# Regrouping of the fused scale, mask and softmax matmul kernel from half-height to quarter-height row blocks, with new mask tiles, buffer counts and loop order

A Trainium2 kernel in Tile, reviewed for correctness before it was run.

## The reference

~~~python
import numpy as np
def setup_inputs():
    batch, m, k, n = 16, 512, 512, 512
    return {
        "x": np.random.randn(batch, m, k).astype(np.float32),
        "weight": np.random.randn(k, n).astype(np.float32),
        "scale": np.float32(0.125),
        "mask": (np.triu(np.ones((m, n))) == 0).astype(np.float32),
    }
def reference(x: np.ndarray, weight: np.ndarray, scale: float,
              mask: np.ndarray) -> np.ndarray:
    y = scale * np.matmul(x, weight)
    y = np.where(mask == 1, y, -1e9)
    y_max = np.max(y, axis=-1, keepdims=True)
    y_exp = np.exp(y - y_max)
    return (y_exp / np.sum(y_exp, axis=-1, keepdims=True)).astype(np.float32)
import numpy as _np_drawn
_drawn = setup_inputs
def setup_inputs():
    _np_drawn.random.seed(199779177)
    return _drawn()
~~~

## The kernel before

This version passed the check below.

~~~python
from contextlib import ExitStack
import concourse.bass as bass
import concourse.tile as tile
from concourse import bass_utils, mybir
from concourse.masks import make_identity
from concourse._compat import with_exitstack
FP32 = mybir.dt.float32
BF16 = mybir.dt.bfloat16
AF = mybir.ActivationFunctionType
ALU = mybir.AluOpType
MASK_NEG = -512.0
P = 128
X_BUFS = 5
OUT_BUFS = 4
@with_exitstack
def kernel_body(
    ctx: ExitStack,
    tc: tile.TileContext,
    x: bass.AP,
    weight: bass.AP,
    scale: float,
    mask: bass.AP,
    out: bass.AP,
):
    nc = tc.nc
    B, M, K = x.shape
    K2, N = weight.shape
    assert K == K2 and N == 512 and K == 512 and M == 512 and B % 4 == 0
    KT = K // P
    E = 4
    S = 8
    T = 4
    HP = P // 2
    HB = 2 * P
    G = B // 2
    U = 2 * G
    const = ctx.enter_context(tc.tile_pool(name="const", bufs=1))
    x_pool = ctx.enter_context(tc.tile_pool(name="xf", bufs=X_BUFS))
    xb_pool = ctx.enter_context(tc.tile_pool(name="xb", bufs=2))
    xt_pool = ctx.enter_context(tc.tile_pool(name="xt", bufs=2))
    sum_pool = ctx.enter_context(tc.tile_pool(name="sums", bufs=4))
    psum_t = ctx.enter_context(tc.tile_pool(name="psum_t", bufs=4, space=bass.MemoryType.PSUM))
    psum_y = ctx.enter_context(tc.tile_pool(name="psum_y", bufs=4, space=bass.MemoryType.PSUM))
    x_r = x.rearrange("(c e) (h p t) k -> c h p e (t k)", e=E, h=2, t=S)
    out_r = out.rearrange("(c e) (h p t) n -> c h p e (t n)", e=E, h=2, t=S)
    ident_bf = const.tile([P, P], BF16, name="ident_bf")
    w_f32 = const.tile([P, KT, N], FP32, name="w_f32")
    w_bf = const.tile([P, KT, N], BF16, name="w_bf")
    spread = const.tile([P, S // 2, P], BF16, name="spread")
    zeros = const.tile([P, N], BF16, name="zeros")
    band = const.tile([P, 2, 2, HB], BF16, name="band")
    ots = [const.tile([P, S, N], FP32, name=f"ot{i}") for i in range(OUT_BUFS)]
    st_x, st_xb, st_pt, st_xt, st_sum = {}, {}, {}, {}, {}
    seq = tc.keep_in_program_order
    def slots(u):
        return slice(T * (u % 2), T * (u % 2) + T)
    def load(g, part=slice(0, S)):
        if g not in st_x:
            st_x[g] = x_pool.tile([P, S, K], FP32, name="xf")
        run = slice(part.start * K, part.stop * K)
        seq(nc.sync.dma_start(st_x[g].rearrange("p t k -> p (t k)")[:, run], x_r[g // 2, g % 2][:, :, run]))
    def cast(u):
        xb = xb_pool.tile([P, T, K], BF16, name="xb")
        seq(nc.vector.tensor_copy(xb, st_x[u // 2][:, slots(u)]))
        st_xb[u] = xb
    def transpose(u):
        xb = st_xb.pop(u)
        st_pt[u] = [psum_t.tile([P, 2, T, P], BF16, name="pt") for _ in range(2)]
        for kt in range(KT):
            for t in range(T):
                seq(
                    nc.tensor.transpose(
                        st_pt[u][kt // 2][:, kt % 2, t],
                        xb[:, t].rearrange("p (k kt) -> p kt k", kt=KT)[:, kt],
                        ident_bf,
                    )
                )
    def evict(u):
        xt = xt_pool.tile([P, KT, T, P], BF16, name="xt")
        pt = st_pt.pop(u)
        seq(nc.vector.tensor_copy(xt[:, 0:2], pt[0]))
        seq(nc.scalar.copy(xt[:, 2:4], pt[1]))
        st_xt[u] = xt
    def multiply(u):
        h = u // 2 % 2
        NC = (h + 1) * HB
        xt = st_xt.pop(u)
        ot = ots[u // 2 % OUT_BUFS][:, slots(u)]
        rsum = sum_pool.tile([P, T], FP32, name="rsum")
        for t in range(T):
            py = psum_y.tile([P, N], FP32, name="py")
            for kt in range(KT):
                seq(
                    nc.tensor.matmul(
                        py[:, :NC],
                        lhsT=xt[:, kt, t],
                        rhs=w_bf[:, kt, :NC],
                        start=(kt == 0),
                        stop=(kt == KT - 1),
                    )
                )
            seq(
                nc.tensor.matmul(
                    py[:, h * HB : NC],
                    lhsT=spread[:, (slots(u).start + t) // 2],
                    rhs=band[:, h, t % 2],
                    start=False,
                    stop=True,
                    skip_group_check=True,
                )
            )
            seq(
                nc.scalar.activation(
                    out=ot[:, t, :NC],
                    in_=py[:, :NC],
                    func=AF.Exp,
                    bias=0.0,
                    scale=float(scale),
                    accum_out=rsum[:, t : t + 1],
                )
            )
        st_sum[u] = rsum
    def normalise(u):
        ot = ots[u // 2 % OUT_BUFS][:, slots(u)]
        NC = (u // 2 % 2 + 1) * HB
        rinv = sum_pool.tile([P, T], FP32, name="rinv")
        seq(nc.vector.reciprocal(rinv, st_sum.pop(u)))
        for t in range(T):
            seq(nc.vector.tensor_scalar_mul(ot[:, t, :NC], ot[:, t, :NC], rinv[:, t : t + 1]))
        if u % 4 == 0:
            seq(nc.gpsimd.memset(ot[0:E, 0, :HB], 1.0 / N))
    def store(g, part=slice(0, S)):
        ot = ots[g % OUT_BUFS]
        run = slice(part.start * N, part.stop * N)
        seq(nc.sync.dma_start(out_r[g // 2, g % 2][:, :, run], ot.rearrange("p t n -> p (t n)")[:, run]))
    load(0, slots(0))
    seq(nc.sync.dma_start(w_f32, weight.rearrange("(p kt) n -> p kt n", kt=KT)))
    RUN = N + HB
    mask_f32 = ots[OUT_BUFS - 1].rearrange("p t n -> p (t n)")[:, : 2 * RUN].rearrange(
        "p (h c) -> p h c", h=2
    )
    seq(
        nc.sync.dma_start(
            mask_f32,
            bass.AP(
                tensor=mask.tensor,
                offset=mask.offset,
                ap=[[2 * N, P], [HB * (N + 1), 2], [1, RUN]],
            ),
        )
    )
    load(0, slots(1))
    for g in range(1, X_BUFS):
        load(g)
    nc.vector.memset(zeros, 0.0)
    def spin(n):
        idle = psum_y.tile([P, N], FP32, name="py")
        for _ in range(n):
            seq(nc.tensor.matmul(idle, lhsT=zeros[:, :P], rhs=zeros, start=True, stop=True))
    spin(12)
    make_identity(nc, ident_bf)
    for i in range(0, OUT_BUFS, 2):
        nc.vector.memset(ots[i][:, :, HB:], 0.0)
        nc.gpsimd.memset(ots[i][0:E, 0, HB:], 1.0 / N)
    for e in range(E):
        seq(
            nc.scalar.copy(
                spread.rearrange("q j (p e) -> q j p e", e=E)[:, :, :, e],
                ident_bf.rearrange("q (p j) -> q j p", j=S // 2),
            )
        )
    cast(0)
    transpose(0)
    spin(12)
    evict(0)
    seq(nc.vector.tensor_copy(w_bf[:, 0:2], w_f32[:, 0:2]))
    seq(nc.scalar.copy(w_bf[:, 2:4], w_f32[:, 2:4]))
    for i in range(2):
        seq(
            nc.vector.tensor_scalar(
                out=band[:, :, i],
                in0=mask_f32[:, :, i * N : i * N + HB],
                scalar1=-MASK_NEG,
                scalar2=MASK_NEG,
                op0=ALU.mult,
                op1=ALU.add,
            )
        )
    cast(1)
    for u in range(U + 1):
        if u < 2:
            multiply(u)
        if u + 1 < U:
            transpose(u + 1)
        if u + 2 < U:
            cast(u + 2)
        if u + 1 < U:
            evict(u + 1)
        if 2 <= u < U:
            multiply(u)
        if u >= 1:
            normalise(u - 1)
            g, second = divmod(u - 1, 2)
            if g in (0, G - 1):
                store(g, slots(u - 1))
            elif second:
                store(g)
            if second and g + X_BUFS < G:
                load(g + X_BUFS)
_INS = ['x', 'weight', 'scale', 'mask']
_OUTS = [((16, 512, 512), 'float32')]
_NUMBERS = {'scale': 0.125}
def kernel(**inputs):
    import numpy as _np
    import concourse.bacc as _bacc
    import concourse.tile as _tile
    from concourse import mybir as _mybir
    from concourse.bass_utils import run_bass_kernel_spmd as _run
    nc = _bacc.Bacc("TRN2", target_bir_lowering=False, num_devices=1)
    arrays, args = {}, []
    for name in _INS:
        if name in _NUMBERS:
            args.append(_NUMBERS[name])
            continue
        a = _np.ascontiguousarray(inputs[name])
        if a.dtype.kind in "iu":
            a = a.astype(_np.int64)
        arrays[f"in_{name}_dram"] = a
        args.append(nc.dram_tensor(f"in_{name}_dram", a.shape, _mybir.dt.from_np(a.dtype), kind="ExternalInput").ap())
    for i, (shape, dtype) in enumerate(_OUTS):
        dt = _mybir.dt.from_np(_np.dtype(dtype))
        args.append(nc.dram_tensor(f"out_{i}_dram", shape, dt, kind="ExternalOutput").ap())
    with _tile.TileContext(nc) as tc:
        kernel_body(tc, *args)
    r = _run(nc, [arrays], core_ids=[0])
    got = tuple(r.results[0][f"out_{i}_dram"] for i in range(len(_OUTS)))
    return got[0]
~~~

## The change

The kernel computes a causal-masked softmax of scale * (x @ weight), skipping columns that the mask always removes. The change processes rows in quarters of 128 instead of halves of 256, so each group computes only `(q + 1) * P` columns and only one 128x128 diagonal block needs the mask added through the tensor engine. Groups shrink to four row slots, the widest quarter runs first, and x and output get eight smaller buffers each. Evictions now run ahead of the multiply in each trip after the first, with three buffers for the cast and transposed tiles.

~~~diff
--- before.py
+++ after.py
@@ -9,10 +9,11 @@
 AF = mybir.ActivationFunctionType
 ALU = mybir.AluOpType
 MASK_NEG = -512.0
 P = 128
-X_BUFS = 5
-OUT_BUFS = 4
+S = 4
+T = 4
+X_BUFS = 8
 @with_exitstack
 def kernel_body(
     ctx: ExitStack,
     tc: tile.TileContext,
@@ -24,45 +25,50 @@
 ):
     nc = tc.nc
     B, M, K = x.shape
     K2, N = weight.shape
-    assert K == K2 and N == 512 and K == 512 and M == 512 and B % 4 == 0
+    assert K == K2 and N == 512 and K == 512 and M == 512 and B % S == 0
     KT = K // P
-    E = 4
-    S = 8
-    T = 4
-    HP = P // 2
-    HB = 2 * P
-    G = B // 2
-    U = 2 * G
+    E = S
+    Q = M // P
+    R = S // T
+    OUT_BUFS = 8 * T // S
+    G = B // E * Q
+    U = G * R
     const = ctx.enter_context(tc.tile_pool(name="const", bufs=1))
     x_pool = ctx.enter_context(tc.tile_pool(name="xf", bufs=X_BUFS))
-    xb_pool = ctx.enter_context(tc.tile_pool(name="xb", bufs=2))
-    xt_pool = ctx.enter_context(tc.tile_pool(name="xt", bufs=2))
+    xb_pool = ctx.enter_context(tc.tile_pool(name="xb", bufs=3))
+    xt_pool = ctx.enter_context(tc.tile_pool(name="xt", bufs=3))
     sum_pool = ctx.enter_context(tc.tile_pool(name="sums", bufs=4))
     psum_t = ctx.enter_context(tc.tile_pool(name="psum_t", bufs=4, space=bass.MemoryType.PSUM))
     psum_y = ctx.enter_context(tc.tile_pool(name="psum_y", bufs=4, space=bass.MemoryType.PSUM))
-    x_r = x.rearrange("(c e) (h p t) k -> c h p e (t k)", e=E, h=2, t=S)
-    out_r = out.rearrange("(c e) (h p t) n -> c h p e (t n)", e=E, h=2, t=S)
+    x_r = x.rearrange("(c e) (q p t) k -> c q p e (t k)", e=E, q=Q, t=S)
+    out_r = out.rearrange("(c e) (q p t) n -> c q p e (t n)", e=E, q=Q, t=S)
     ident_bf = const.tile([P, P], BF16, name="ident_bf")
     w_f32 = const.tile([P, KT, N], FP32, name="w_f32")
     w_bf = const.tile([P, KT, N], BF16, name="w_bf")
-    spread = const.tile([P, S // 2, P], BF16, name="spread")
+    diag_f32 = const.tile([P, Q, P], FP32, name="diag_f32")
+    diag_bf = const.tile([P, Q, P], BF16, name="diag_bf")
+    spread = const.tile([P, S, P], BF16, name="spread")
     zeros = const.tile([P, N], BF16, name="zeros")
-    band = const.tile([P, 2, 2, HB], BF16, name="band")
     ots = [const.tile([P, S, N], FP32, name=f"ot{i}") for i in range(OUT_BUFS)]
     st_x, st_xb, st_pt, st_xt, st_sum = {}, {}, {}, {}, {}
     seq = tc.keep_in_program_order
+    def quarter(g):
+        return Q - 1 - g % Q
     def slots(u):
-        return slice(T * (u % 2), T * (u % 2) + T)
+        return slice(T * (u % R), T * (u % R) + T)
     def load(g, part=slice(0, S)):
         if g not in st_x:
             st_x[g] = x_pool.tile([P, S, K], FP32, name="xf")
         run = slice(part.start * K, part.stop * K)
-        seq(nc.sync.dma_start(st_x[g].rearrange("p t k -> p (t k)")[:, run], x_r[g // 2, g % 2][:, :, run]))
+        seq(nc.sync.dma_start(st_x[g].rearrange("p t k -> p (t k)")[:, run], x_r[g // Q, quarter(g)][:, :, run]))
+    def load_mask(q):
+        r = slice(q * P, (q + 1) * P)
+        seq(nc.sync.dma_start(diag_f32[:, q], mask[r, r]))
     def cast(u):
         xb = xb_pool.tile([P, T, K], BF16, name="xb")
-        seq(nc.vector.tensor_copy(xb, st_x[u // 2][:, slots(u)]))
+        seq(nc.vector.tensor_copy(xb, st_x[u // R][:, slots(u)]))
         st_xb[u] = xb
     def transpose(u):
         xb = st_xb.pop(u)
         st_pt[u] = [psum_t.tile([P, 2, T, P], BF16, name="pt") for _ in range(2)]
@@ -80,13 +86,24 @@
         pt = st_pt.pop(u)
         seq(nc.vector.tensor_copy(xt[:, 0:2], pt[0]))
         seq(nc.scalar.copy(xt[:, 2:4], pt[1]))
         st_xt[u] = xt
+    def mask_to_bf(q):
+        seq(
+            nc.vector.tensor_scalar(
+                out=diag_bf[:, q],
+                in0=diag_f32[:, q],
+                scalar1=-MASK_NEG,
+                scalar2=MASK_NEG,
+                op0=ALU.mult,
+                op1=ALU.add,
+            )
+        )
     def multiply(u):
-        h = u // 2 % 2
-        NC = (h + 1) * HB
+        q = quarter(u // R)
+        NC = (q + 1) * P
         xt = st_xt.pop(u)
-        ot = ots[u // 2 % OUT_BUFS][:, slots(u)]
+        ot = ots[u // R % OUT_BUFS][:, slots(u)]
         rsum = sum_pool.tile([P, T], FP32, name="rsum")
         for t in range(T):
             py = psum_y.tile([P, N], FP32, name="py")
             for kt in range(KT):
@@ -100,11 +117,11 @@
                     )
                 )
             seq(
                 nc.tensor.matmul(
-                    py[:, h * HB : NC],
-                    lhsT=spread[:, (slots(u).start + t) // 2],
-                    rhs=band[:, h, t % 2],
+                    py[:, q * P : NC],
+                    lhsT=spread[:, slots(u)][:, t],
+                    rhs=diag_bf[:, q],
                     start=False,
                     stop=True,
                     skip_group_check=True,
                 )
@@ -120,93 +137,77 @@
                 )
             )
         st_sum[u] = rsum
     def normalise(u):
-        ot = ots[u // 2 % OUT_BUFS][:, slots(u)]
-        NC = (u // 2 % 2 + 1) * HB
+        q = quarter(u // R)
+        ot = ots[u // R % OUT_BUFS][:, slots(u)]
+        NC = (q + 1) * P
         rinv = sum_pool.tile([P, T], FP32, name="rinv")
         seq(nc.vector.reciprocal(rinv, st_sum.pop(u)))
         for t in range(T):
             seq(nc.vector.tensor_scalar_mul(ot[:, t, :NC], ot[:, t, :NC], rinv[:, t : t + 1]))
-        if u % 4 == 0:
-            seq(nc.gpsimd.memset(ot[0:E, 0, :HB], 1.0 / N))
+        if q == 0 and u % R == 0:
+            seq(nc.gpsimd.memset(ot[0:E, 0, :P], 1.0 / N))
     def store(g, part=slice(0, S)):
-        ot = ots[g % OUT_BUFS]
         run = slice(part.start * N, part.stop * N)
-        seq(nc.sync.dma_start(out_r[g // 2, g % 2][:, :, run], ot.rearrange("p t n -> p (t n)")[:, run]))
+        ot = ots[g % OUT_BUFS].rearrange("p t n -> p (t n)")
+        seq(nc.sync.dma_start(out_r[g // Q, quarter(g)][:, :, run], ot[:, run]))
     load(0, slots(0))
     seq(nc.sync.dma_start(w_f32, weight.rearrange("(p kt) n -> p kt n", kt=KT)))
-    RUN = N + HB
-    mask_f32 = ots[OUT_BUFS - 1].rearrange("p t n -> p (t n)")[:, : 2 * RUN].rearrange(
-        "p (h c) -> p h c", h=2
-    )
-    seq(
-        nc.sync.dma_start(
-            mask_f32,
-            bass.AP(
-                tensor=mask.tensor,
-                offset=mask.offset,
-                ap=[[2 * N, P], [HB * (N + 1), 2], [1, RUN]],
-            ),
-        )
-    )
-    load(0, slots(1))
+    load_mask(Q - 1)
+    if R > 1:
+        load(0, slots(1))
     for g in range(1, X_BUFS):
         load(g)
+        if g < Q:
+            load_mask(quarter(g))
     nc.vector.memset(zeros, 0.0)
     def spin(n):
         idle = psum_y.tile([P, N], FP32, name="py")
         for _ in range(n):
             seq(nc.tensor.matmul(idle, lhsT=zeros[:, :P], rhs=zeros, start=True, stop=True))
-    spin(12)
+    spin(9)
     make_identity(nc, ident_bf)
-    for i in range(0, OUT_BUFS, 2):
-        nc.vector.memset(ots[i][:, :, HB:], 0.0)
-        nc.gpsimd.memset(ots[i][0:E, 0, HB:], 1.0 / N)
-    for e in range(E):
-        seq(
-            nc.scalar.copy(
-                spread.rearrange("q j (p e) -> q j p e", e=E)[:, :, :, e],
-                ident_bf.rearrange("q (p j) -> q j p", j=S // 2),
-            )
+    seq(
+        nc.scalar.copy(
+            spread.rearrange("k t (p e) -> k t p e", e=E),
+            ident_bf.rearrange("k (p t) -> k t p", t=S).unsqueeze(3).to_broadcast([P, S, P // S, E]),
         )
+    )
+    for i in range(OUT_BUFS):
+        NC = (quarter(i) + 1) * P
+        if NC < N:
+            nc.gpsimd.memset(ots[i][:, :, NC:], 0.0)
+        if NC == P:
+            nc.gpsimd.memset(ots[i][0:E, 0, NC:], 1.0 / N)
     cast(0)
     transpose(0)
-    spin(12)
+    spin(3)
     evict(0)
     seq(nc.vector.tensor_copy(w_bf[:, 0:2], w_f32[:, 0:2]))
     seq(nc.scalar.copy(w_bf[:, 2:4], w_f32[:, 2:4]))
-    for i in range(2):
-        seq(
-            nc.vector.tensor_scalar(
-                out=band[:, :, i],
-                in0=mask_f32[:, :, i * N : i * N + HB],
-                scalar1=-MASK_NEG,
-                scalar2=MASK_NEG,
-                op0=ALU.mult,
-                op1=ALU.add,
-            )
-        )
+    mask_to_bf(Q - 1)
     cast(1)
     for u in range(U + 1):
-        if u < 2:
-            multiply(u)
+        if u == 0:
+            multiply(0)
         if u + 1 < U:
             transpose(u + 1)
+            evict(u + 1)
         if u + 2 < U:
             cast(u + 2)
-        if u + 1 < U:
-            evict(u + 1)
-        if 2 <= u < U:
+        if 0 < u < U:
+            if u % R == 0 and u // R < Q:
+                mask_to_bf(quarter(u // R))
             multiply(u)
         if u >= 1:
+            g, part = divmod(u - 1, R)
             normalise(u - 1)
-            g, second = divmod(u - 1, 2)
             if g in (0, G - 1):
                 store(g, slots(u - 1))
-            elif second:
+            elif part == R - 1:
                 store(g)
-            if second and g + X_BUFS < G:
+            if part == R - 1 and g + X_BUFS < G:
                 load(g + X_BUFS)
 _INS = ['x', 'weight', 'scale', 'mask']
 _OUTS = [((16, 512, 512), 'float32')]
 _NUMBERS = {'scale': 0.125}
~~~

## The check

The check is the build for the chip, then a run in the instruction-level simulator with its race detector on. The run must end, and the outputs must be finite and agree with the reference within bounds. The ways it can end:

A. it passes
B. a data race: two accesses to the same memory (SBUF, PSUM or DRAM) that nothing orders, a PSUM bank conflict among them
C. a semaphore race: a wait that different increments can meet, or an increment or clear that is not ordered with a wait and can change what the wait sees
D. deadlock or hang: instructions wait on each other for ever, whether the build finds the cycle, the simulator stops, or the run times out
E. NaN or inf turns up in an output or on the way
F. wrong values: finite, but they differ from the reference by more than the check allows
G. a read of memory that was never written or still holds another tile's data, or an access out of bounds
H. the build refuses the kernel: no space, an operand or instruction that the hardware rules do not allow, or a check of the builder such as low-precision accumulation
I. the chip stops the program with an error

## The review, before the run

**Constants.** `S = T = 4` gives `R = 1`, `Q = 4`, `OUT_BUFS = 8`, `G = U = 16`. `slots(u)` is always 0:4. No use of `HB`, `RUN` or `band` survives.

**Layout.** `"(c e) (q p t) k -> c q p e (t k)"` has p = 32, so partition p*4+e, slot t holds batch 4c+e, row 128q+4p+t. `out_r` uses the same map. `g // Q` and `quarter(g)` visit all 16 (c, q) pairs once. The load shape [32, 4, 2048] against 128 partitions was already used by the old half-load.

**Mask.** `spread` must be 1 where k = 4p+t for every e. `ident_bf.rearrange("k (p t) -> k t p")` gives exactly that, and the zero-step broadcast supplies e. Both access patterns have at most three free dimensions. `diag_bf[:, q]` is 0 where the mask is 1 and -512 elsewhere, both exact in bf16. Blocks left of the diagonal are all ones and blocks right of it all zeros, so `NC = (q + 1) * P` suffices. Block 3 is converted before the loop; blocks 2, 1 and 0 at u = 1, 2, 3, each ahead of its `multiply(u)`. `load_mask` covers all four blocks.

**PSUM.** `pt` is 2*4*128*2 = 2048 bytes, so four banks; `py` takes the other four. `start=(kt == 0)` writes `py[:, :NC]`, and the mask matmul with `start=False` lands inside those columns. By the Trainium skill's "PSUM — Partial Sum Buffer", the bits are set there, so it adds. The exp reads only `:NC`, all written.

**Slots and deadlock.**
- At trip u, `evict(u + 1)` takes the slot of xt(u-2). Its `multiply(u - 2)` is earlier on PE, and xt(u) stays live in another of three slots.
- `cast(u + 2)` reuses xb(u-1), which was transposed at trip u-2.
- `transpose(u + 1)` reuses the two `pt` tiles of u-1, already evicted.
- PE order is T0, M0, T1, T2, M1, T3, M2. ACT order is exps(0), E1, E2, exps(1), E3. No wait points forward in program order.
- `load(g + 8)` is queued at trip g+1 and reuses x(g), cast at trip g-2 (earlier for the first groups). Its consumer `cast(g + 8)` comes at trip g+6.
- The last trip u = 16 only normalises and stores group 15.

**Output tiles.** Exp writes `:NC`, DVE normalises in place, and the store reads the whole tile. Tile orders these, and exp(u+8) waits for store(u). The prefill of `ots[i][:, :, NC:]` uses `quarter(i)`. Since 8 is a multiple of 4, every later g using that tile has the same quarter, so the zeros stay valid. The mask no longer borrows an output tile. For q = 3 there is no tail and all 512 columns are written.

**Row 0.** It is fully masked, and the reference gives 1/512. The tail is preset through `ots[i][0:E, 0, NC:]` for i = 3 and 7. The head is set by the memset under `q == 0` after the DVE multiplies. The two prefill memsets overlap, but both are GpSimd instructions on one tracked tile, and partitions 0–3 belong to one core in each.

**Space.** ots 64 KiB, x 64 KiB, xb and xt 24 KiB, and weights, masks and small tiles about 17 KiB total about 169 KiB. The Trainium skill's "SBUF — State Buffer" leaves about 208 KiB usable.

**Numerics.** Scaled y has a standard deviation near 2.8, so exp without a max is safe. The mask adds -64 before exp, about 1.6e-28, so row 0 keeps a normal sum and a finite reciprocal. The bf16 rounding is unchanged.

**Least trust.** The `unsqueeze(3).to_broadcast(...)` source of the `spread` copy is the only new operand form. Its shape and stride check out. Next is the same-engine overlap of the prefill memsets.

A 0.93, B 0.015, C 0.005, D 0.01, E 0.003, F 0.012, G 0.005, H 0.018, I 0.002

Forecast: A

## The result

The version passed the check. It also gave the right result on a Trainium2 chip.

## An earlier try

An earlier version of this change read memory that it had not written, or went out of bounds:

~~~text
RuntimeError: Attempt to read data for sbuf tensor diag_bf_80 (id: 10) accessed memory that's uninitialized
~~~

From that version to this one:

~~~diff
--- before.py
+++ after.py
@@ -196,12 +196,12 @@
         if u + 2 < U:
             cast(u + 2)
         if 0 < u < U:
+            if u % R == 0 and u // R < Q:
+                mask_to_bf(quarter(u // R))
             multiply(u)
         if u >= 1:
             g, part = divmod(u - 1, R)
             normalise(u - 1)
-            if part == R - 1 and g + 1 < Q:
-                mask_to_bf(quarter(g + 1))
             if g in (0, G - 1):
                 store(g, slots(u - 1))
             elif part == R - 1:
~~~

## Why

**Mask blocks before their readers.** This is the one place that a failed run marks. `multiply(u)` reads `rhs=diag_bf[:, q]` with `q = quarter(u // R)`. With `R = 1`, groups 0 to 3 need blocks 3, 2, 1 and 0. Block 3 is written by `mask_to_bf(Q - 1)` ahead of the loop. At u = 1, 2 and 3, `mask_to_bf(quarter(u // R))` stands directly above `multiply(u)`, so the matmul is traced as a read after a write and waits for VectorE.

The earlier try put `mask_to_bf(quarter(g + 1))` below `multiply(u)` in the same trip, with `g` equal to `u - 1`. At u = 1, `multiply(1)` read block 2, while the only line that writes block 2 came later in that trip. Program order then makes the write wait for the read, not the reverse. The simulator stopped on `diag_bf_80`, reporting memory that is "uninitialized". The diff between the two versions moves only this call and restates its condition for the same three blocks, so the two results decide the point. That the failing read was trip 1's is counted from the code; the message names no trip.

**Mask addition in PSUM.** The four weight matmuls write `py[:, :NC]`, the first with `start=(kt == 0)`. The mask matmul writes `py[:, q * P : NC]` with `start=False`, inside those columns, so it adds. `spread` selects row k = 4p + t for every batch e, which matches the row map of `x_r`. A selector ordered the other way would add another row's mask and give finite wrong values (not run).

**Constant tails of the output tiles.** The fill loop writes `ots[i][:, :, NC:]` once, with the width of `quarter(i)`. Group g uses tile g % 8, and 8 is a multiple of `Q = 4`, so each tile always serves one quarter. With six tiles, group 6 (quarter 1) would land in tile 0, whose columns from 256 on still hold group 0's results; they would be stored as finite wrong values (not run).

**Row 0.** It is partitions 0 to 3, slot 0 of a `q == 0` group. The memset of `ot[0:E, 0, :P]` follows the multiplies by `rinv`. Placed before them, 1/512 would be multiplied by a very large reciprocal (not run). The tail memset follows the zero fill on the same engine.

**Reused slots.**
- `evict(u + 1)` stands before `multiply(u)` for u ≥ 1. With three `xt` buffers it takes the slot of xt(u-2), whose last reader is `multiply(u - 2)`, earlier in the code. Two would pass the same count (not run).
- `transpose(u + 1)` takes the two `pt` tiles of u-1, evicted at trip u-2, or before the loop for u = 1.
- `cast(u + 2)` takes the slot of xb(u-1), transposed at trip u-2, or before the loop for u = 1.
- `load(g + X_BUFS)` at trip g+1 takes the slot of a tile cast by trip g-2, or earlier for the first groups.
- `rsum` and `rinv` have four slots each, and `reciprocal` reads `rsum` one trip after `multiply` fills it.

**What the evidence leaves open.** Only the placement of `mask_to_bf` has a failing counterpart. The other points rest on counting and on the passing run. No run shown of the changed kernel tried other values of `S`, `T`, `R` or the buffer counts, and nothing shown gives the speed.

## On a chip

The version gave the right result on a Trainium2 chip, so for this input little stays open, though nothing shown repeats the run or gives timing. Nothing shown says whether the simulator models GpSimd cores overtaking each other, which the Trainium skill's "GPSIMD Engine Reference" warns of for consecutive instructions; here the two overlapping fills share partitions 0 to 3, which that page gives to a single core.

## The review in hindsight

The forecast was right. The step that decided it was "Block 3 is converted before the loop; blocks 2, 1 and 0 at u = 1, 2, 3, each ahead of its `multiply(u)`." The earlier try failed exactly there, with the conversion in the right trip but below its reader. Counting the writes per block would have passed both versions; the comparison of line order inside one trip separates them.

The paragraph on least trust named the broadcast source of the `spread` copy and the overlapping prefills; the placement of `mask_to_bf`, new in this change and conditional inside the loop, had been settled correctly in one clause. There is one real gap. The statement "No wait points forward in program order" rests on listed orders for PE and ACT only. VectorE's order, with its casts, eviction halves, mask conversions and normalising, was not written out, and the `sums` slots were not counted. Both hold: each VectorE instruction in the loop reads what earlier lines wrote (for `mask_to_bf`, a DMA issued before the loop) and takes slots whose readers stand earlier in the code, and `rsum` is read one trip after it is filled against four slots.

## What to carry to other kernels

When a one-time preparation is split up and moved into a loop, write down for each piece the trip and the line where it is produced and where it is first read; being in the same trip is not enough, the producer must stand above the reader. A tracker of dependencies that follows program order turns a misplaced producer into a write after a read, and the reader then meets unwritten memory, as the earlier try did. When buffers keep a prefilled part over many trips, check that the buffer count is a multiple of the period of the pattern prefilled.
